# A change to a kernel

A Trainium2 kernel in raw Bass. Each change is traced through the code before it is run; then its result is given, and at the end why.

## The inputs

From the reference program:

~~~python
D_MODEL = 1024
BATCH = 1
SEQ = 512
DEPTH = 1
GRID_W = 64
CTX_LEN = 256
RET_HEADS = 4
RET_DK = 128
RET_DV = 128
RET_CHUNK = 128
WIN_HEADS = 8
WIN_KV_HEADS = 2
WIN_HEAD_DIM = 64
WINDOW = 128
WIN_BLOCK = 128
NA_HEADS = 8
NA_HEAD_DIM = 64
NA_ROWS_MAX = 8
NA_COLS = 16
N_EXPERTS = 16
EXPERT_HIDDEN = 1024
CAPACITY_FACTOR = 2
N_BRANCHES = 3
N_MOD = 6
ROPE_BASE = 10000.0
EPS = 1e-6
NEG_INF = -1e30
RET_QK = RET_HEADS * RET_DK
RET_V = RET_HEADS * RET_DV
WIN_Q = WIN_HEADS * WIN_HEAD_DIM
WIN_KV = WIN_KV_HEADS * WIN_HEAD_DIM
NA_W = NA_HEADS * NA_HEAD_DIM
IN_SPLITS = (('q_r', RET_QK), ('k_r', RET_QK), ('v_r', RET_V), ('g_r', RET_V),
             ('q_w', WIN_Q), ('k_w', WIN_KV), ('v_w', WIN_KV),
             ('q_n', NA_W), ('k_n', NA_W), ('v_n', NA_W),
             ('gates', N_BRANCHES * D_MODEL))
IN_COLS = 2 * RET_QK + 2 * RET_V + WIN_Q + 2 * WIN_KV + 3 * NA_W + N_BRANCHES * D_MODEL
KV_NAMES = ('k_r', 'v_r', 'k_w', 'v_w', 'k_n', 'v_n')
def setup_inputs(seed=0):
    out = dict(first_inputs(seed))
    for name, value in second_inputs(seed + 1).items():
        if name != "x":
            out[name + "_2"] = value
    return out
def setup_inputs(seed=0):
    import zlib
    import numpy as np
    out = dict(_drawn_inputs(seed))
    spreads = {}
    factors = {'b_mod': 2.985,
     'g_mix': 7.649,
     'g_ffn': 7.759,
     'ret_gn': 8.0,
     'win_sink': 8.0,
     'na_rpb': 8.0,
     'mla_q_norm_2': 8.0,
     'mla_kv_norm_2': 6.026,
     'gla_af_b_2': 5.416,
     'gla_ab_b_2': 5.725,
     'pool_scale_2': 4.481,
     'gla_af_w2_2': 3.973,
     'gla_ab_w2_2': 3.941,
     'gla_norm_2': 4.794}
    for name, (base, spread) in spreads.items():
        noise = np.random.default_rng([zlib.crc32(name.encode()), seed]).standard_normal(out[name].shape)
        drawn = base * np.exp(spread * noise) if base else spread * noise
        out[name] = jnp.asarray(drawn.astype(out[name].dtype))
    for name, factor in factors.items():
        out[name] = (out[name] * factor).astype(out[name].dtype)
    return out
~~~

## The kernel

This version passes the check below. Parts that the changes do not touch are left out, as marked.

~~~python
import concourse.bass as bass
from concourse import mybir
from contextlib import ExitStack
import numpy as np
P = 128
D = 1024
KT = D // P
CTX, SEQ = 256, 512
TOK = CTX + SEQ
TT = TOK // P
EPS = 1e-6
NE, CAP, FF = 16, 64, 1024
# ... lines 13 to 26 left out
LAYERS = (0, 1)
# ... lines 28 to 32 left out
def stream_plan():
    def cols(w, lead, name, c0, n):
        return [((name, t), w, lead, None, np.arange(c0 + t * P, c0 + t * P + P)) for t in range(n)]
# ... lines 36 to 41 left out
    def mod2(l, b):
        return rhs("mod_w_2", (l,), (("mod2", l), b), b * D, D, per=1)
# ... lines 44 to 55 left out
    for f in range(0, KT, 2):
        for b, w, rows in ((0, "w_ret", None), (1, "w_win", win_rows), (2, "w_na", None)):
            for g in (f, f + 1):
                c0 = B1["gates"] + b * D + g * P
# ... lines 60 to 75 stand in the diff
        small[0:16] = B2["af"] + np.arange(16)
        small[32:48] = B2["ab"] + np.arange(16)
        small[64:96] = B2["kr"] + np.arange(32)
        out.append((("small", l), w, (l,), None, small))
# ... lines 80 to 178 left out
        "t_count": np.broadcast_to(inv_count.reshape(1, -1), (P, 4 * TOK)).astype(f),
    }
# ... lines 181 to 186 stand in the diff
CHUNK_DECAYS_AT = (2, 1)
# ... lines 188 to 208 left out
def program(nc, dram, scratch, out):
# ... lines 210 to 227 left out
    with ExitStack() as ctx:
        def sbuf(name, cols):
            return ctx.enter_context(nc.sbuf_tensor(name, [P, cols], f32))
        with nc.sbuf_tensor("residual", [P, KT * TOK], f32) as R, nc.sbuf_tensor("hidden", [P, KT * TOK], f32) as H:
            R3, H3 = (a[:, :].rearrange("p (k t) -> p k t", k=KT) for a in (R, H))
# ... lines 233 to 235 left out
        with nc.sbuf_tensor("late_slots", [P, 4096], f32) as late:
# ... lines 237 to 245 left out
        with nc.sbuf_tensor("arena", [P, ARENA], f32) as arena:
            pass
        MRG = 9216
        with nc.sbuf_tensor("arena_head", [P, MRG + 8 * TOK], f32):
            with nc.sbuf_tensor("merged_low", [P, KT * TOK], f32r) as merged_low:
                pass
        arena_parts = ctx.enter_context(nc.sbuf_tensor("arena_parts", [P, ARENA], f32r))
        small = sbuf("small", 520)
        psum = ctx.enter_context(nc.psum_tensor("psum", [P, 8 * 512], f32))
        sems = {}
        def sem(name):
            if name not in sems:
                sems[name] = ctx.enter_context(nc.semaphore(name))
            return sems[name]
# ... lines 260 to 271 left out
        psum_full = sem("psum_full")
        group_no = {}
        def cols(*name):
            g = group_no[name]
            return psum[:, (g % 3) * 1024:(g % 3) * 1024 + 1024]
        def C(name, n=None):
            a, b = CCOL[name]
            return con[:, a:b]
        def Pm(name):
            a, b = PCOL[name]
            return par[:, a:b]
        def area(at, n):
            assert at + n <= ARENA, (at, n, ARENA)
            return arena[:, at:at + n]
        def split(ap, **kw):
            (k, v), = kw.items()
            return ap.rearrange(f"p ({k} n) -> p {k} n", **kw)
# ... lines 289 to 298 left out
        modA = split(small[:, 0:96], a=48)
        gmA = split(small[:, 96:112], a=KT)
        gmF = small[:, 112:120]
        cond = split(small[:, 120:136], a=KT)
# ... lines 303 to 308 stand in the diff
        rinv = small[:, 280:296]
        nsink = small[:, 296:304]
        lg = small[:, 304:312]
        lt1 = small[:, 312:320]
# ... lines 313 to 320 left out
        tick = small[:, 500:512]
        var = small[:, 436:460]
        rstd = small[:, 460:484]
        totals = {}
        class Eng:
# ... lines 326 to 330 left out
            def next(self, name, n=1):
                self.seen[name] = self.seen.get(name, 0) + n
                return sem(name), self.at(self.seen[name], name)
            def upto(self, name, total):
                self.seen[name] = max(total, self.seen.get(name, 0))
                return sem(name), self.at(total, name)
            def sig(self, name, n=1):
                self.made[name] = self.made.get(name, 0) + n
                self.last = (sem(name), self.made[name], name)
                return sem(name), n
            def read(self, *name):
                g = group_no[name]
                self.last = (psum_free[g % 3], g // 3 + 1, "slot")
                return psum_free[g % 3], 1
            def own(self):
                s, v, key = self.last
                return s, self.at(v, key)
            def written(self, *name):
                return psum_full, self.at(group_no[name] + 1, "groups")
            def taken(self, *name):
                g = group_no[name]
                return psum_free[g % 3], self.at(g // 3 + 1, "slot")
            def begin(self, it, per):
                self.it, self.per, self.start = it, per, (dict(self.seen), dict(self.made))
            def end(self, turns):
                seen, made = self.start
# ... lines 357 to 365 left out
        RET = 6144
# ... lines 367 to 396 left out
        mOUT = split(area(0, KT * TOK), a=KT)
# ... lines 398 to 421 left out
        modB = [split(Pm("bmod2" + str(l)), a=24) for l in LAYERS]
# ... lines 423 to 431 stand in the diff
        eHot = Hlo[:, :, :].rearrange("p k t -> p (k t)")[:, 0:4096].rearrange("p (t n) -> p t n", t=4)
        eHi, eLo = (split(arena_parts[:, at:at + 4096], a=4) for at in (XP, XP + 10240))
        ePG = split(arena_parts[:, XP + 4096:XP + 8192], a=PAIRS)
        eYhi, eYlo = arena_parts[:, XP + 8192:XP + 9216], arena_parts[:, XP + 9216:XP + 10240]
# ... lines 436 to 500 left out
        def _(pe):
            E = Eng(pe, "pe")
            state = dict(g=0, tile=0, owed=0, ended=0, token=0)
            def group(*name):
                g = state["g"]
                group_no[name] = g
                state["g"] += 1
                if g >= 3:
                    pe.wait_ge(psum_free[g % 3], E.at(g // 3, "slot"))
                return psum[:, (g % 3) * 1024:(g % 3) * 1024 + 1024]
            def mm(o, lhsT, rhs, start, stop):
                return nc.tensor.matmul(o, lhsT, rhs, start=start, stop=stop)
            def flip(o, a):
                return nc.tensor.transpose(o, a, C("ident")[0:a.shape[0], 0:a.shape[0]])
            def refill(ins):
                if state["owed"]:
                    ins.then_inc(sem("weights_used"), state["owed"])
                    state["owed"] = 0
# ... lines 519 to 563 left out
            def project_tokens(tiles, name):
                ps = [group(*name, p) for p in range(TT // 2)]
                for i, tile in enumerate(tiles):
# ... lines 567 to 578 left out
                    if i < len(tiles) - 1:
                        ins.then_inc(sem("token_tile_used"), 1)
                        state["token"] += 1
                        split_reader.append((sem("token_tile_used"), state["token"]))
# ... lines 583 to 589 stand in the diff
                for k in range(KT):
                    w = weights((name, b), k)
                    for g in range(4):
                        ins = mm(ps[32 * g:32 * g + 2, 0:256], c[:, k, :], w[:, g * 256:(g + 1) * 256],
                                 k == 0, k == KT - 1)
# ... lines 595 to 600 stand in the diff
                ps = group(name, "column", b)
                for f in range(KT):
                    ins = flip(ps[:, 2 * f:2 * f + 2], modRow[name, b][0:2, f * P:(f + 1) * P])
                    if free:
                        refill(ins)
                ins.then_inc(psum_full, 1)
            def token_sums(name, srcs, tiles):
                ps = group("stat", name)
                for i, src in enumerate(srcs):
                    for t in tiles:
# ... lines 611 to 616 stand in the diff
                    ins = mm(ps[:, t * P:(t + 1) * P], rstd[:, col + t:col + t + 1].to_broadcast([P, P]),
                             C("ident"), True, True)
                ins.then_inc(psum_full, 1)
            def statistics(name, tiles):
                pe.wait_ge(*E.next("squares_added", KT - 1))
                token_sums(name, [nRs], tiles)
                pe.wait_ge(*E.next("rstd_ready"))
                spread(name, 0, tiles)
# ... lines 625 to 629 left out
            def attention(name, score, value, pw):
# ... lines 631 to 639 left out
                def turn(i):
                    pe.wait_ge(*E.taken("S", name, i))
                    ps = group("T", name, i)
                    _, tiles = spans(name, us[i][2])
# ... lines 644 to 646 left out
                def outputs(m, part):
# ... lines 648 to 655 left out
                    _, tiles = spans(name, qi)
# ... lines 657 to 807 left out
            def win_score(ps, t, hh, qi):
                L, tiles = spans("win", qi)
# ... lines 810 to 848 left out
            pe.wait_ge(*E.next("retention_ready", 4))
# ... lines 850 to 855 stand in the diff
                pe.wait_ge(*E.next("ffn_hidden_ready"))
                for tt in range(4):
# ... lines 858 to 863 stand in the diff
                ps = group("HT", tt)
# ... lines 865 to 870 left out
            ps = group("affT")
            for tt in range(4):
# ... lines 873 to 880 stand in the diff
                ins = nc.tensor.transpose(ps[:, tt * NE:(tt + 1) * NE], eC[0:NE, tt * P:(tt + 1) * P],
                                          C("ident")[0:NE, 0:NE])
# ... lines 883 to 932 left out
            def pair(tag, named, j, following):
                g = state["g"] - 1
                def combine_step(e, k):
                    if e and k:
                        for f in range(k - 1, k if k < KT - 1 else KT):
                            if f == 0:
                                pe.wait_ge(psum_free[g % 3], E.at(g // 3 + 1, "slot"))
                            pe.wait_ge(*E.next("combined"))
                            for n, y in enumerate((eYhi, eYlo)):
                                ins = mm(psum[:, (6 + f % 2) * 512:(7 + f % 2) * 512], y[:, f * P:(f + 1) * P],
                                         arena_parts[:, bass.ds(j * SEQ + (XP + 4096 - SEQ), SEQ)], n == 0, n == 1)
                                if n == 0:
                                    refill(ins)
                            ins.then_inc(sem("combine_product"), 1)
                expert_product(tag, "exp_gate", named, eXE, after=combine_step)
                expert_product(tag, "exp_up", named, eXE)
# ... lines 949 to 954 stand in the diff
                    if f == 4:
# ... lines 956 to 968 left out
                    pe.wait_ge(sem("combined"), E.at(E.seen["combined"] + 1, "combined"))
# ... lines 970 to 1004 left out
            for q in range(4):
                ps = group("comb", q)
                for i in range(2):
                    f = 2 * q + i
                    for n, y in enumerate((eYhi, eYlo)):
# ... lines 1010 to 1029 stand in the diff
                    for t in range(2):
                        ps = group("decay", l, d, t)
                        for ci, (c0, n) in enumerate(ALL):
# ... lines 1033 to 1169 left out
                def mixing():
                    w = split(weights("pool_w", l)[:, 0:512], a=4)
                    for g in range(4):
                        pe.wait_ge(*E.next("pooled"))
                        ps = group("mixed", l, g)
                        for ci, (c0, n) in enumerate(own):
                            ins = mm(ps[:, ci * 512:ci * 512 + n], w[:, g, :], pO[:, g, c0:c0 + n], True, True)
                        ins.then_inc(psum_full, 1)
# ... lines 1178 to 1183 stand in the diff
            totals["groups"] = state["g"]
        @block.scalar
        def _(act):
            E = Eng(act, "act")
            act_ = nc.scalar.activation
            def square(src, k, view):
# ... lines 1190 to 1192 left out
                act_(view(dst), view(src[:, k, :]), ACT.Square).then_inc(*E.sig("squares_ready"))
                if k == KT - 1:
                    E.seen["squares_added"] += 3
            def squares(src, view=lambda a: a, before=None):
                for k in range(KT):
                    if before:
                        before(k)
                    square(src, k, view)
            def root(name, pick):
                act.wait_ge(*E.own())
                act_(tick[:, 7:8], C("eps"), ACT.Sqrt)
                act.wait_ge(*E.taken("stat", name))
                act_(pick(rstd), pick(var), ACT.Sqrt).then_inc(*E.sig("std_ready"))
            def pick_tokens(c0, n):
                return lambda a: a[:, c0:c0 + n]
# ... lines 1208 to 1225 left out
            def modulation_rows(name, b):
                act.wait_ge(*E.written(name, "row", b))
                ps = cols(name, "row", b)
                for g in range(4):
                    ins = act_(modRow[name, b][0:2, g * 256:(g + 1) * 256], ps[32 * g:32 * g + 2, 0:256], ACT.Copy)
                ins.then_inc(*E.read(name, "row", b))
# ... lines 1232 to 1248 left out
            def evac(name, dst, chunks=None, n=None, func=ACT.Copy, rows=(0, P), ahead=False, **kw):
# ... lines 1250 to 1253 left out
                src = ps[:, 0:n] if chunks is None else bank_view(ps, chunks)
                act_(dst, src, func, **kw).then_inc(*E.read(*name))
            def attention(name, pw, y, col0, sink=False, before=None):
# ... lines 1257 to 1259 left out
                def exps(i):
                    t, hh, qi = us[i]
                    L, _ = spans(name, qi)
# ... lines 1263 to 1409 left out
            act_(tick[:, 0:1], C("eps"), ACT.Copy).then_inc(*E.sig("act_stage_done"))
# ... lines 1411 to 1413 left out
            img = lambda a: a[:, CTX:TOK]
            for k in range(KT):
                if k < KT - 2:
                    high()
                act.wait_ge(*E.next("residual_ready"))
# ... lines 1419 to 1424 stand in the diff
            act.wait_ge(*E.next("pool_stage_done"))
# ... lines 1426 to 1433 left out
                ins.then_inc(*E.read("router", n))
# ... lines 1435 to 1441 stand in the diff
                for e in range(2):
                    rows = slice(64 * e, 64 * e + 64)
# ... lines 1444 to 1448 left out
            def pair(tag, following):
# ... lines 1450 to 1458 left out
                act_(eYhi, cols(tag, "exp_down"), ACT.Copy, scale=eGate).then_inc(*E.sig("expert_high"))
            with act.Fori(0, PAIRS - 1) as it:
# ... lines 1461 to 1480 stand in the diff
                act.wait_ge(*E.next("residual_saved", 16))
                shift_in(modB[l], 0, ALL)
# ... lines 1483 to 1534 left out
                def chunk_exps(c):
                    QI, QS, KS, _ = gChunk(c % 2)
# ... lines 1537 to 1545 left out
                for c in OWN_CHUNKS[l]:
# ... lines 1547 to 1555 left out
                    src = split(ps, b=2)[:, :, 0:256].rearrange("p b (t n) -> p t b n", t=2)
# ... lines 1557 to 1624 left out
        def _(dve):
            E = Eng(dve, "dve")
            V = nc.vector
            stt, tt_, ts_ = V.scalar_tensor_tensor, V.tensor_tensor, V.tensor_scalar
            def add_square(k, view=lambda a: a):
                dve.wait_ge(*E.next("squares_ready", 1 if k > 1 else 2))
                dve.wait_ge(*E.own())
                tt_(view(nRs), view(nRs), view(nSq[:, (k - 1) % 3, :]), ALU.add).then_inc(*E.sig("squares_added"))
            def add_squares(view=lambda a: a):
                for k in range(1, KT):
                    add_square(k, view)
# ... lines 1636 to 1638 left out
            def inverse_std(name, c0, n, size):
                dve.wait_ge(*E.written("stat", name))
                ps = cols("stat", name)
                ts_(var[:, c0:c0 + n], ps[:, c0:c0 + n], 1.0 / size, EPS, ALU.mult, ALU.add)\
                    .then_inc(*E.read("stat", name))
                inverse(c0, n)
            def spread_done(name):
                dve.wait_ge(*E.own())
                V.memset(tick[:, 3:4], 0.0).then_inc(*E.read("rstd", name))
# ... lines 1648 to 1654 left out
            def scale_and_part(name, gain):
                dve.wait_ge(*E.written("rstd", name))
                ps = cols("rstd", name)
                def low(k):
                    dve.wait_ge(*E.next("hidden_high"))
                    tt_(Hlo[:, k, :], H3[:, k, :], Hhi[:, k, :], ALU.subtract).then_inc(*E.sig("hidden_ready"))
                for k in range(KT):
                    stt(H3[:, k, 0:CTX], R3[:, k, 0:CTX], gain(k, 1), ps[:, 0:CTX], ALU.mult, ALU.mult)
                    stt(H3[:, k, CTX:TOK], R3[:, k, CTX:TOK], gain(k, 0), ps[:, CTX:TOK],
                        ALU.mult, ALU.mult).then_inc(*E.sig("scaled_ready"))
                    if k >= 2:
                        low(k - 2)
                spread_done(name)
                low(KT - 2)
                low(KT - 1)
# ... lines 1670 to 1684 left out
            def attention(name, pw, y, col0, sink=False):
# ... lines 1686 to 1688 left out
                def maxes(i):
                    t, hh, qi = us[i]
                    L, _ = spans(name, qi)
# ... lines 1692 to 1782 left out
            def modulation_add(name, b, mod, bias):
                dve.wait_ge(*E.written(name, "column", b))
                ps = cols(name, "column", b)
                tt_(mod[:, 8 * b:8 * b + 8, :], split(ps[:, 0:16], a=8), split(Pm(bias)[:, 16 * b:16 * b + 16], a=8),
                    ALU.add).then_inc(*E.read(name, "column", b))
                dve.wait_ge(*E.taken(name, "column", b))
            def gained(gm, mod, gain):
                stt(gm, mod[:, 8:16, :], 1.0, split(Pm(gain), a=KT), ALU.add, ALU.mult).then_inc(*E.sig("dve_step"))
                dve.wait_ge(*E.own())
# ... lines 1792 to 1797 stand in the diff
            tt_(lg, lt2, lt1, ALU.subtract).then_inc(*E.sig("dve_step"))
            dve.wait_ge(*E.own())
            ts_(lg[:, 4:8], lg[:, 4:8], -1.0, None, ALU.mult).then_inc(*E.sig("dve_step"))
# ... lines 1801 to 1879 left out
            V.tensor_copy(wKb[64:128, :], wK[64:128, :]).then_inc(*E.sig("dve_step"))
# ... lines 1881 to 1895 left out
            img = lambda a: a[:, CTX:TOK]
# ... lines 1897 to 1904 left out
                V.tensor_copy(tick[:, 4:5], R3[:, f, TOK - 1:TOK]).then_inc(*E.sig("residual_ready"))
# ... lines 1906 to 1935 left out
            for n in range(CAP // 8):
# ... lines 1937 to 1939 left out
                V.match_replace(b, top8[0:NE, :], a, -1.0).then_inc(*E.sig("dve_step"))
                dve.wait_ge(*E.own())
            ts_(eM[0:NE, :], eW[0:NE, (CAP // 8) % 2, :], 0.0, None, ALU.is_lt).then_inc(*E.sig("dve_step"))
            dve.wait_ge(*E.own())
            V.memset(eA[0:NE, :], 1.0).then_inc(*E.sig("dve_step"))
            dve.wait_ge(*E.own())
            V.tensor_tensor_scan(eC[0:NE, :], eA[0:NE, :], eM[0:NE, :], 0.0, ALU.mult, ALU.add).then_inc(*E.sig("dve_step"))
            dve.wait_ge(*E.own())
            tt_(eC[0:NE, :], eC[0:NE, :], eM[0:NE, :], ALU.mult).then_inc(*E.sig("dve_step"))
# ... lines 1949 to 1954 stand in the diff
            dve.wait_ge(*E.taken("pos"))
            slots = C("slots").unsqueeze(1).to_broadcast([P, NE, CAP])
# ... lines 1957 to 1971 left out
            set_gates()
# ... lines 1973 to 1980 stand in the diff
                dve.wait_ge(*E.own())
                V.tensor_copy(tick[:, 6:7], ps[:, 0:1]).then_inc(*E.read(*n))
            def pair(tag, following):
                for f in range(KT):
                    dve.wait_ge(*E.next("combine_product"))
                    stt(R3[:, f, CTX:TOK], psum[:, (6 + f % 2) * 512:(7 + f % 2) * 512], modA[:, 40 + f, 0:1],
                        R3[:, f, CTX:TOK], ALU.mult, ALU.add).then_inc(*E.sig("combined"))
                dve.wait_ge(*E.taken(tag, "exp_gate"))
                dve.wait_ge(*E.written(tag, "exp_up"))
                ps = cols(tag, "exp_up")
# ... lines 1991 to 1996 stand in the diff
                    .then_inc(*E.sig("hidden_first"))
# ... lines 1998 to 2013 left out
            for q in range(4):
                dve.wait_ge(*E.written("comb", q))
                ps = cols("comb", q)
                for i in range(2):
# ... lines 2018 to 2020 left out
                    if i == 0:
                        ins.then_inc(*E.sig("residual_ready"))
                    else:
# ... lines 2024 to 2041 stand in the diff
            for l in LAYERS:
# ... lines 2043 to 2062 stand in the diff
                        dve.wait_ge(*E.next("decay_abs"))
                        dve.wait_ge(*E.written("decay", l, d, t))
                        ps = cols("decay", l, d, t)
                        bias = Pm(("afb", "abb")[d] + L)[:, t:t + 1]
                        ts_(tok_view(gLM[:, 2 * d + t, :], ALL), bank_view(ps, ALL), bias, 0.0,
                                   ALU.add, ALU.min).then_inc(*E.read("decay", l, d, t))
# ... lines 2069 to 2076 left out
                        ins = V.tensor_tensor_scan(gB[:, a, sl], C("ones"), gLM[:, a, sl], 0.0,
                                                   ALU.mult, ALU.add)
# ... lines 2079 to 2096 left out
                def chunk_exponents(c):
                    QI, QS, KS, _ = gChunk(c % 2)
# ... lines 2099 to 2176 left out
                V.tensor_copy(v, ps[:, q0:q0 + qn]).then_inc(*E.sig("dve_step"))
# ... lines 2178 to 2249 left out
                def mixing():
                    for g in range(4):
# ... lines 2252 to 2255 left out
                        stt(y, bank_view(ps, own), Pm("pscale" + L)[:, g:g + 1], y, ALU.mult, ALU.mult).then_inc(*E.read("mixed", l, g))
# ... lines 2257 to 2262 stand in the diff
                ps = cols("rstd", ("post", l))
                for k in range(KT):
                    if l == 0:
                        stt(mOUT[:, k, 0:CTX], mOUT[:, k, 0:CTX], pgB[:, k, 1:2], ps[:, 0:CTX],
                            ALU.mult, ALU.mult)
# ... lines 2268 to 2273 stand in the diff
            G_ = nc.gpsimd
            pool.dma_start(par[:, :], dram["params"]).then_inc(sem("params_loaded"), 16)
            pool.dma_start(con[:, :], dram["consts"]).then_inc(sem("consts_loaded"), 16)
            pool.dma_start(R3, dram["acts"]).then_inc(sem("residual_loaded"), 16)
            pool.dma_start(rTab, dram["t_ret"]).then_inc(sem("ret_tables_loaded"), 16)
# ... lines 2279 to 2311 left out
            pool.dma_start(R3[:, :, CTX:TOK], dram["acts"][:, :, CTX:TOK]).then_inc(sem("residual_reloaded"), 16)
            pool.dma_start(R3[:, :, 0:CTX], dram["ctx2"]).then_inc(sem("ctx2_loaded"), 16)
            low(6)
            pool.wait_ge(*E.own())
            G_.memset(tick[:, 2:3], 0.0).then_inc(*E.sig("pool_stage_done"))
            pool.wait_ge(*E.next("act_stage_done"))
# ... lines 2318 to 2329 stand in the diff
                pool.wait_ge(*E.next("act_stage_done"))
                pool.wait_ge(*E.next("dve_stage_done"))
                pool.dma_start(area(MW, 1024), dram["t_mla"]).then_inc(sem("mla_tables_loaded"), 16)
                low(2)
                pool.wait_ge(*E.own())
                G_.memset(tick[:, 2:3], 0.0).then_inc(*E.sig("pool_stage_done"))
                pool.wait_ge(*E.next("act_stage_done"))
                pool.wait_ge(*E.next("dve_stage_done"))
                pool.dma_start(pCnt, dram["t_count"]).then_inc(sem("counts_loaded"), 16)
# ... lines 2339 to 2371 left out
                    ins.then_inc(*E.sig("pooled"))
# ... lines 2373 to 2382 stand in the diff
                        .then_inc(*E.sig("residual_updated"))
        @block.sync
        def _(sp):
            def load(u, s, used=None):
                if used is not None:
                    sp.wait_ge(sem("weights_used"), used)
                sp.dma_start(slot(s), dram["weights"][u, :, :]).then_inc(loaded[s], 16)
# ... lines 2390 to 2405 left out
            sp.wait_ge(sem("assigned"), 1)
# ... lines 2407 to 2412 left out
            for i in range(NSLOT):
                s = (e1 + i) % NSLOT
# ... lines 2415 to 2421 stand in the diff
                sp.wait_ge(loaded[s], 16 * slot_turns[s])
def tiled(a):
    return a.reshape(-1, P, a.shape[1]).transpose(1, 0, 2).reshape(P, -1)
# ... lines 2425 to 2427 left out
    for i, (name, w, lead, rows, cols) in enumerate(plan):
# ... lines 2429 to 2444 left out
def pack_params(x):
# ... lines 2446 to 2448 left out
    both = lambda a, b: np.stack([col(a), col(b)], 2).reshape(P, -1)
# ... lines 2450 to 2466 left out
def kernel(**inputs):
# ... lines 2468 to 2483 left out
    dram = {k[3:]: nc.dram_tensor(k, v.shape, f32, kind="ExternalInput").ap() for k, v in arrays.items()}
    out = nc.dram_tensor("out_x", (P, KT, SEQ), f32, kind="ExternalOutput").ap()
    dram["spill"] = nc.dram_tensor("spilled_projections", (FILLERS, P, TOK), f32, kind="Internal").ap()
    dram["values"] = nc.dram_tensor("neighbourhood_values", (SEQ, 512), f32, kind="Internal").ap()
    scratch = nc.dram_tensor("saved_residual", (P, KT, TOK), f32, kind="Internal").ap()
# ... lines 2489 to 2491 left out
~~~

## The check

Each version is built for the chip and then run in the instruction-level simulator with its race detector on. The run must end, and the outputs must be finite and agree with the reference within bounds. A version can fail by a data race, a semaphore race, a deadlock, NaN or inf, wrong values, a read of memory that it has not written, or a refusal by the build. The simulator fills memory that was never written with NaN and refuses most reads of bytes that still belong to an earlier tile.

## Change 1, to the kernel above

~~~diff
--- before.py
+++ after.py
@@ -60,16 +60,15 @@
                 out.append((("gate", b, g), "w_in", (0,), None, np.arange(c0, c0 + P)))
             out.append((("branch", b, f), w, (0,), rows, np.arange(f * P, f * P + 2 * P)))
     out += cols("w_out", (0,), "w_out", 0, KT)
-    out += mod2(0, 2)
+    out += mod2(0, 2) + mod2(1, 0)
     for j in range(PAIRS):
         for kind in ("exp_gate", "exp_up", "exp_down"):
             both = [rhs("w_" + kind, (0, 2 * j + e), (kind, j, e), 0, FF, per=1) for e in (0, 1)]
             out += [tile for k in range(KT) for tile in (both[0][k], both[1][k])]
-    out += mod2(1, 0) + mod2(1, 1)
     for l in LAYERS:
         w = "w_in_2"
         if l == 1:
-            out += mod2(1, 2)
+            out += mod2(1, 1) + mod2(1, 2)
         out += cols(w, (l,), ("gq", l), B2["gq"], 2) + cols(w, (l,), ("gk", l), B2["gk"], 2)
         out += rhs(w, (l,), ("gv", l), B2["gv"], 512)
         small = np.full(P, -1)
@@ -181,6 +180,7 @@
 GRID_ROWS, GRID_COLS = 8, 64
 IMG_CHUNKS = ((0, CTX), (CTX, SEQ))
 FILLERS = 13
+POOL_ADDS = 5
 FILL_DECAYS = (5, 8)
 FILL_KEYS = (1, 0)
 FILL_STATES = 2
@@ -303,6 +303,10 @@
         cond2 = split(small[:, 136:152], a=KT)
         gmB = split(small[:, 200:216], a=KT)
         pgB = split(small[:, 216:232], a=KT)
+        finalSquared = split(small[:, 152:168], a=KT)
+        gmC = small[:, 168:176]
+        rFinal = small[:, 176:180]
+        scaled = small[:, 180:184]
         negmax = small[:, 232:248]
         sums = small[:, 248:264]
         esink = small[:, 264:280]
@@ -423,9 +427,12 @@
         modRow = {("mod1", b): area(D * b if b < 2 else RET + 19200, D) for b in range(6)}
         modRow.update({(("mod2", 0), 0): area(WIN + 11008, D), (("mod2", 0), 1): area(AT2, D),
                        (("mod2", 0), 2): area(RET + 19200, D)})
-        modRow.update({(("mod2", 1), b): area(D * b, D) for b in range(3)})
+        modRow.update({(("mod2", 1), b): area(D * b if b else RET + 19200, D) for b in range(3)})
         nSq = split(area(ARENA - 4 * TOK, 3 * TOK), a=3)
         nRs = area(ARENA - TOK, TOK)
+        iSq = split(area(10240, KT * SEQ), a=KT)
+        cSq = split(H[:, 4096:4096 + KT * CTX], a=KT)
+        rSqs = split(area(12288, KT * TOK), a=KT)
         def attn_area(at):
             return split(area(at, 2 * TOK), a=2), split(area(at + 2 * TOK, 4 * TOK), a=4)
         XP = 0
@@ -583,7 +590,7 @@
                     else:
                         split_reader.append((psum_full, state["g"]))
                     done()
-            def modulation_sums(name, b, c):
+            def modulation_sums(name, b, c, each=lambda k: None):
                 ps = group(name, "row", b)
                 if state["owed"] and (name, b) != ("mod1", 1):
                     refill(mm(ps[0:2, 512:513], C("ident")[:, 0:2], C("ident")[:, 0:1], True, True))
@@ -595,6 +602,7 @@
                         if g == 0:
                             refill(ins)
                     done()
+                    each(k)
                 ins.then_inc(psum_full, 1)
             def modulation_turn(name, b, free=True):
                 pe.wait_ge(*E.taken(name, "row", b))
@@ -611,6 +619,13 @@
                         at = i * TT + t
                         ins = mm(ps[:, at:at + 1], src[:, t * P:(t + 1) * P], C("ones")[:, 0:1], True, True)
                 ins.then_inc(psum_full, 1)
+            def add_up(ps, k, src, tiles, weight, first=True):
+                for i, t in enumerate(tiles):
+                    n = weight.shape[1]
+                    ins = mm(ps[:, i * n:(i + 1) * n], src[:, k, t * P:(t + 1) * P], weight,
+                             k == 0 and i == 0, k == KT - 1 and i == len(tiles) - 1)
+                if k == KT - 1:
+                    ins.then_inc(psum_full, 1)
             def spread(name, col, tiles):
                 ps = group("rstd", name)
                 for t in tiles:
@@ -850,6 +865,7 @@
             merge(0, IMG, [split(Y, a=4) for Y in (YA, YB, YC)], (), src0=CTX)
             w_out(0, lambda f: ("w_out", f), IMG)
             statistics("ffn", range(2, TT))
+            modulation_sums(("mod2", 0), 2, cond2)
             pe.wait_ge(*E.next("router_loaded", 16))
             ps = [group("router", n) for n in range(2)]
             for k in range(KT):
@@ -858,6 +874,7 @@
                     at = (tt % 2) * 512
                     ins = mm(ps[tt // 2][:, at:at + NE], H3[:, k, CTX + tt * P:CTX + (tt + 1) * P], eWR[:, k, :],
                              k == 0, k == KT - 1)
+                    refill(ins)
                     if k == KT - 1 and tt % 2:
                         ins.then_inc(psum_full, 1)
             def hidden_turn(tt):
@@ -873,8 +890,9 @@
                 ins = flip(ps[0:NE, tt * P:(tt + 1) * P], aff[:, tt, :])
             ins.then_inc(psum_full, 1)
             hidden_turn(3)
-            modulation_sums(("mod2", 0), 2, cond2)
-            modulation_turn(("mod2", 0), 2, free=False)
+            modulation_turn(("mod2", 0), 2)
+            modulation_sums(("mod2", 1), 0, cond2)
+            modulation_turn(("mod2", 1), 0, free=False)
             pe.wait_ge(*E.next("slots_ready"))
             ps = group("pos")
             for tt in range(4):
@@ -949,6 +967,11 @@
                 if following is not None:
                     pe.wait_ge(*E.next("selected"))
                     gather(tag, eSel)
+                else:
+                    pe.wait_ge(*E.next("context_squares", KT))
+                    ps = group("stat", "context")
+                    for k in range(KT):
+                        add_up(ps, k, cSq, range(2), C("ones")[:, 0:1])
                 pe.wait_ge(*E.next("expert_hidden"))
                 ps = group(tag, "HF")
                 for f in range(KT):
@@ -1010,20 +1033,34 @@
                         ins = mm(ps[:, i * 512:(i + 1) * 512], y[:, f * P:(f + 1) * P], ePG[:, PAIRS - 1, :],
                                  n == 0, n == 1)
                 ins.then_inc(psum_full, 1)
-            modulation_sums(("mod2", 1), 0, cond2)
-            statistics("final", range(2, TT))
+            ps = group("stat", ("pre", 0))
+            for k in range(KT):
+                pe.wait_ge(*E.next("norm_squares"))
+                add_up(ps, k, iSq, range(4), finalSquared[:, k, :])
+            pe.wait_ge(*E.next("rstd_ready"))
+            spread(("pre", 0), 0, range(TT))
             for l in LAYERS:
                 own = ALL if l == 0 else IMG
-                modulation_sums(("mod2", 1), 1 + l, cond2)
-                statistics(("pre", l), range(TT))
+                if l == 1:
+                    modulation_sums(("mod2", 1), 1, cond2)
+                    modulation_turn(("mod2", 1), 1)
+                    opened = []
+                    def residual_sums(k):
+                        if k == 0:
+                            opened.append(group("stat", ("pre", 1)))
+                        pe.wait_ge(*E.next("norm_squares"))
+                        add_up(opened[0], k, rSqs, range(TT), C("ones")[:, 0:1])
+                    modulation_sums(("mod2", 1), 2, cond2, each=residual_sums)
+                    pe.wait_ge(*E.next("rstd_ready"))
+                    spread(("pre", 1), 0, range(TT))
                 for t in range(2):
                     project_tile((("gq", l), t), ("gq", l, t), own, first=t == 0)
                 for t in range(2):
                     project_tile((("gk", l), t), ("gk", l, t), ALL)
                 project_tokens([(("gv", l), i) for i in range(4)], ("gv", l))
                 project_tile(("small", l), ("small", l), ALL)
-                for b in range(2) if l == 0 else (2,):
-                    modulation_turn(("mod2", 1), b)
+                if l == 1:
+                    modulation_turn(("mod2", 1), 2)
                 w2 = weights("decay_w2", l)
                 pe.wait_ge(*E.taken("small", l))
                 for d in range(2):
@@ -1178,6 +1215,12 @@
                     done()
                     pe.wait_ge(*E.next("branches_ready", 4))
                 merge(("l", l), own, [YM, YP, YG], (l,), mixing=mixing)
+                if l == 0:
+                    ps = group("rstd", "final")
+                    for t in range(4):
+                        ins = mm(ps[:, t * P:(t + 1) * P], rFinal[:, t:t + 1].to_broadcast([P, P]), C("ident"),
+                                 True, True)
+                    ins.then_inc(psum_full, 1)
                 w_out(("l", l), lambda f: (("w_out", l), f), own)
                 statistics(("post", l), OWN_CHUNKS[l])
             assert state["tile"] == len(plan) and len(split_reader) == len(split_tiles)
@@ -1419,6 +1462,7 @@
                 square(R3, k, img)
             root("ffn", pick_tokens(2, 4))
             shift_in(modA, 24, IMG, parted=False)
+            modulation_rows(("mod2", 0), 2)
             act.wait_ge(*E.own())
             act_(tick[:, 0:1], C("eps"), ACT.Copy).then_inc(*E.sig("act_stage_done"))
             act.wait_ge(*E.next("dve_stage_done"))
@@ -1435,7 +1479,7 @@
             for tt in range(4):
                 act.wait_ge(*E.written("HT", tt))
                 act_(eHi[:, tt, :], cols("HT", tt), ACT.Copy).then_inc(*E.sig("turned_high"))
-            modulation_rows(("mod2", 0), 2)
+            modulation_rows(("mod2", 1), 0)
             evac(("first", "XE"), eXT, n=1024)
             def take_gates():
                 act.wait_ge(*E.next("pair_gates"))
@@ -1461,20 +1505,26 @@
                 E.begin(it, {"groups": 6, "slot": 2, "pair_gates": 1, "gate_set": 1})
                 pair("loop", it + 1)
                 E.end(PAIRS - 1)
+            act.wait_ge(*E.next("ctx2_loaded", 16))
+            for k in range(KT):
+                act_(cSq[:, k, :], R3[:, k, 0:CTX], ACT.Square).then_inc(*E.sig("context_squares"))
             pair("last", None)
-            squares(R3, img, before=lambda k: act.wait_ge(*E.next("residual_ready")))
-            root("final", pick_tokens(2, 4))
-            modulation_rows(("mod2", 1), 0)
+            for k in range(KT):
+                act.wait_ge(*E.next("residual_ready"))
+                act_(iSq[:, k, :], img(R3[:, k, :]), ACT.Square).then_inc(*E.sig("norm_squares"))
             for l in LAYERS:
                 own = ALL if l == 0 else IMG
                 view = (lambda a: a) if l == 0 else img
+                if l == 1:
+                    modulation_rows(("mod2", 1), 1)
+                    for k in range(KT):
+                        act.wait_ge(*E.next("residual_updated" if k < POOL_ADDS else "residual_updated_late"))
+                        act_(rSqs[:, k, :], R3[:, k, :], ACT.Square).then_inc(*E.sig("norm_squares"))
+                    modulation_rows(("mod2", 1), 2)
+                root(("pre", l), pick_tokens(0, TT))
                 if l == 0:
-                    act.wait_ge(*E.next("ctx2_loaded", 16))
-                    squares(R3, before=lambda k: act.wait_ge(*E.next("residual_ready")))
-                else:
-                    squares(R3, before=lambda k: act.wait_ge(*E.next("residual_updated")))
-                modulation_rows(("mod2", 1), 1 + l)
-                root(("pre", l), pick_tokens(0, TT))
+                    act.wait_ge(*E.next("second_variances"))
+                    act_(rstd[:, 8:12], var[:, 2:6], ACT.Sqrt).then_inc(*E.sig("std_ready"))
                 high_again()
                 high()
                 high()
@@ -1792,6 +1842,9 @@
             dve.wait_ge(*E.next("params_loaded", 16))
             dve.wait_ge(*E.next("consts_loaded", 16))
             ts_(nsink, Pm("sink"), -1.0, None, ALU.mult)
+            V.memset(finalSquared[:, :, 0:1], 1.0)
+            by_feature = lambda a: a.rearrange("p (a b) -> p a b", b=1)
+            tt_(finalSquared[:, :, 1:2], by_feature(Pm("gfinal")), by_feature(Pm("gfinal")), ALU.mult)
             dve.wait_ge(*E.next("decay_ln"))
             ts_(lt2, Pm("decay"), 0.0, None, ALU.min).then_inc(*E.sig("dve_step"))
             dve.wait_ge(*E.own())
@@ -1949,6 +2002,7 @@
             dve.wait_ge(*E.own())
             V.tensor_scalar_add(eC[0:NE, :], eC[0:NE, :], -1.0).then_inc(*E.sig("slots_ready"))
             modulation_add(("mod2", 0), 2, modB[0], "bmod20")
+            modulation_add(("mod2", 1), 0, modB[1], "bmod21")
             dve.wait_ge(*E.written("pos"))
             ps = cols("pos")
             V.tensor_copy(posn, split(ps[:, 0:4 * NE], a=4)).then_inc(*E.read("pos"))
@@ -1973,8 +2027,9 @@
             slots_turned(1)
             tokens("first", "XT")
             slots_turned(3)
-            for y in (eYhi, eYlo):
-                V.memset(y.bitcast(f32), 0.0).then_inc(*E.sig("combined"))
+            V.memset(eYhi.bitcast(f32), 0.0)
+            V.memset(eYlo.bitcast(f32), 0.0).then_inc(*E.sig("combined"))
+            V.memset(tick[:, 8:9], 0.0).then_inc(*E.sig("combined"))
             for n in [k for k in group_no if k[0] == "pad"]:
                 dve.wait_ge(*E.written(*n))
                 ps = cols(*n)
@@ -1991,6 +2046,10 @@
                 tt_(eHID[:, 0:512], eSG[:, 0:512], ps[:, 0:512], ALU.mult).then_inc(*E.sig("expert_hidden"))
                 tt_(eHID[:, 512:1024], eSG[:, 512:1024], ps[:, 512:1024], ALU.mult)\
                     .then_inc(*E.read(tag, "exp_up"))
+                if not following:
+                    dve.wait_ge(*E.written("stat", "context"))
+                    ts_(var[:, 0:2], cols("stat", "context")[:, 0:2], 1.0 / D, EPS, ALU.mult, ALU.add)\
+                        .then_inc(*E.read("stat", "context"))
                 dve.wait_ge(*E.next("hidden_turned"))
                 ps = cols(tag, "HF")
                 V.tensor_copy(eHF[:, 0:4, :].rearrange("p a n -> p (a n)"), ps[:, 0:512])\
@@ -2024,18 +2083,30 @@
                         ins.then_inc(*E.read("comb", q))
                         dve.wait_ge(*E.taken("comb", q))
                         V.tensor_copy(tick[:, 4:5], R3[:, f, TOK - 1:TOK]).then_inc(*E.sig("residual_ready"))
-                if q >= 2:
-                    add_square(2 * q - 3, img)
-                    add_square(2 * q - 2, img)
-            for k in range(KT - 3, KT):
-                add_square(k, img)
-            inverse_std("final", 2, 4, D)
-            dve.wait_ge(*E.written("rstd", "final"))
-            ps = cols("rstd", "final")
-            for k in range(KT):
-                stt(R3[:, k, CTX:TOK], R3[:, k, CTX:TOK], Pm("gfinal")[:, k:k + 1], ps[:, CTX:TOK],
-                    ALU.mult, ALU.mult).then_inc(*E.sig("residual_ready"))
-            spread_done("final")
+            gained(gmB, modB[0], "pre0")
+            tt_(by_feature(gmC), gmB[:, :, 0:1], by_feature(Pm("gfinal")), ALU.mult).then_inc(*E.sig("dve_step"))
+            dve.wait_ge(*E.own())
+            dve.wait_ge(*E.written("stat", ("pre", 0)))
+            both = split(cols("stat", ("pre", 0))[:, 0:8], a=4)
+            by_tile = lambda a: a.rearrange("p (a b) -> p a b", b=1)
+            V.tensor_copy(by_tile(scaled), both[:, :, 1:2])
+            ts_(by_tile(var[:, 2:6]), both[:, :, 0:1], 1.0 / D, EPS, ALU.mult, ALU.add)\
+                .then_inc(*E.read("stat", ("pre", 0)))
+            dve.wait_ge(*E.taken("stat", ("pre", 0)))
+            dve.wait_ge(*E.next("std_ready"))
+            V.reciprocal(rstd[:, 0:6], rstd[:, 0:6]).then_inc(*E.sig("dve_step"))
+            dve.wait_ge(*E.own())
+            tt_(scaled, scaled, rstd[:, 2:6], ALU.mult).then_inc(*E.sig("dve_step"))
+            dve.wait_ge(*E.own())
+            tt_(scaled, scaled, rstd[:, 2:6], ALU.mult).then_inc(*E.sig("dve_step"))
+            dve.wait_ge(*E.own())
+            ts_(var[:, 2:6], scaled, 1.0 / D, EPS, ALU.mult, ALU.add).then_inc(*E.sig("second_variances"))
+            V.tensor_copy(rFinal, rstd[:, 2:6]).then_inc(*E.sig("dve_step"))
+            dve.wait_ge(*E.own())
+            dve.wait_ge(*E.next("std_ready"))
+            V.reciprocal(rstd[:, 8:12], rstd[:, 8:12]).then_inc(*E.sig("dve_step"))
+            dve.wait_ge(*E.own())
+            tt_(rstd[:, 2:6], rFinal, rstd[:, 8:12], ALU.mult).then_inc(*E.sig("rstd_ready"))
             def post_gain(l):
                 tt_(pgB, modB[l][:, 16:24, :], split(Pm("post" + str(l)), a=KT), ALU.mult).then_inc(*E.sig("dve_step"))
                 dve.wait_ge(*E.own())
@@ -2043,20 +2114,18 @@
                 own = ALL if l == 0 else IMG
                 view = (lambda a: a) if l == 0 else (lambda a: a[:, CTX:TOK])
                 L = str(l)
-                gained(gmB, modB[l], "pre" + L)
                 if l == 0:
                     post_gain(l)
-                if l == 0:
                     dve.wait_ge(*E.next("ctx2_loaded", 16))
-                    dve.wait_ge(*E.next("residual_ready", 3 * KT))
-                add_squares()
-                inverse_std(("pre", l), 0, TT, D)
-                if l == 1:
-                    dve.wait_ge(*E.next("residual_updated", KT))
-                scale_and_part(("pre", l), lambda k, c: gmB[:, k, c:c + 1])
-                for b in range(2) if l == 0 else (2,):
-                    modulation_add(("mod2", 1), b, modB[1], "bmod21")
-                if l == 1:
+                    dve.wait_ge(*E.next("residual_ready", 2 * KT))
+                    scale_and_part(("pre", l), lambda k, c: gmB[:, k, 1:2] if c else gmC[:, k:k + 1])
+                else:
+                    modulation_add(("mod2", 1), 1, modB[1], "bmod21")
+                    gained(gmB, modB[l], "pre" + L)
+                    inverse_std(("pre", l), 0, TT, D)
+                    dve.wait_ge(*E.next("residual_updated", POOL_ADDS))
+                    scale_and_part(("pre", l), lambda k, c: gmB[:, k, c:c + 1])
+                    modulation_add(("mod2", 1), 2, modB[1], "bmod21")
                     post_gain(l)
                 for d in range(2):
                     for t in range(2):
@@ -2257,6 +2326,14 @@
                     dve.wait_ge(*E.taken("mixed", l, 3))
                     V.tensor_copy(tick[:, 5:6], YP[:, 3, TOK - 1:TOK]).then_inc(*E.sig("branches_ready", 4))
                 merge(("l", l), own, mixing)
+                dve.wait_ge(*E.next("residual_reloaded", 32 - 16 * l))
+                if l == 0:
+                    dve.wait_ge(*E.written("rstd", "final"))
+                    ps = cols("rstd", "final")
+                    for k in range(KT):
+                        stt(R3[:, k, CTX:TOK], R3[:, k, CTX:TOK], Pm("gfinal")[:, k:k + 1], ps[:, 0:SEQ],
+                            ALU.mult, ALU.mult)
+                    spread_done("final")
                 add_squares(view)
                 inverse_std(("post", l), *((0, TT) if l == 0 else (2, 4)), D)
                 dve.wait_ge(*E.written("rstd", ("post", l)))
@@ -2268,6 +2345,11 @@
                     stt(mOUT[:, k, CTX:TOK], mOUT[:, k, CTX:TOK], pgB[:, k, 0:1], ps[:, CTX:TOK],
                         ALU.mult, ALU.mult).then_inc(*E.sig("update_ready"))
                 spread_done(("post", l))
+                dve.wait_ge(sem("update_ready"), E.made["update_ready"])
+                for k in range(POOL_ADDS, KT):
+                    tt_(view(R3[:, k, :]), view(R3[:, k, :]), view(mOUT[:, k, :]), ALU.add)\
+                        .then_inc(*E.sig("residual_updated_late"))
+                dve.wait_ge(*E.own())
         @block.gpsimd
         def _(pool):
             E = Eng(pool, "pool")
@@ -2318,12 +2400,14 @@
             pool.wait_ge(*E.next("dve_stage_done"))
             pool.dma_start(eWR, dram["router"]).then_inc(sem("router_loaded"), 16)
             for l in LAYERS:
+                kept = slice(CTX, TOK) if l == 0 else slice(0, TOK)
                 if l == 0:
                     pool.wait_ge(*E.next("ctx2_loaded", 16))
-                    pool.wait_ge(*E.next("residual_ready", 3 * KT))
+                    pool.wait_ge(*E.next("residual_ready", 2 * KT))
                 else:
                     pool.wait_ge(*E.own())
-                pool.dma_start(scratch, R3).then_inc(sem("residual_saved"), 16)
+                    pool.wait_ge(*E.next("residual_updated_late", KT - POOL_ADDS))
+                pool.dma_start(scratch[:, :, kept], R3[:, :, kept]).then_inc(sem("residual_saved"), 16)
                 low(24)
                 pool.wait_ge(*E.own())
                 G_.memset(tick[:, 2:3], 0.0).then_inc(*E.sig("pool_stage_done"))
@@ -2373,10 +2457,12 @@
                 low(21 + 4 * len(parted(("l", l))))
                 pool.wait_ge(*E.written("gate", ("l", l), 2, KT - 1))
                 pool.wait_ge(*E.next("residual_saved", 16))
-                pool.dma_start(R3, scratch).then_inc(sem("residual_reloaded"), 16)
+                pool.dma_start(R3[:, :, kept], scratch[:, :, kept]).then_inc(sem("residual_reloaded"), 16)
+                if l == 0:
+                    pool.dma_start(R3[:, :, 0:CTX], dram["ctx2"]).then_inc(sem("residual_reloaded"), 16)
                 low(6)
-                pool.wait_ge(sem("residual_reloaded"), 16 * (l + 2))
-                for k in range(KT):
+                pool.wait_ge(sem("residual_reloaded"), 16 * (l + 3))
+                for k in range(POOL_ADDS):
                     pool.wait_ge(*E.next("update_ready"))
                     v = slice(0, TOK) if l == 0 else slice(CTX, TOK)
                     G_.tensor_tensor(R3[:, k, v], R3[:, k, v], mOUT[:, k, v], ALU.add)\
@@ -2415,7 +2501,9 @@
                 load(e1 + i, s, e1 - per + expert_order.index(s) + 1)
             in_turn(e1 + NSLOT, loads)
             for k in range(KT):
-                sp.wait_ge(sem("residual_updated"), KT + k + 1)
+                late = k >= POOL_ADDS
+                sp.wait_ge(sem("residual_updated_late" if late else "residual_updated"),
+                           KT - POOL_ADDS + k - POOL_ADDS + 1 if late else POOL_ADDS + k + 1)
                 sp.dma_start(out[:, k, :], R3[:, k, CTX:TOK]).then_inc(sem("output_written"), 16)
             sp.wait_ge(sem("output_written"), 16 * KT)
             for s in range(NSLOT + EXTRA):
~~~

### Trace

1. Hunks in order.
- Plan: tiles of `mod2(1, 0)` move before the experts, and `mod2(1, 1)` moves to layer 1.
- `POOL_ADDS = 5` is new.
- `small` columns 152 to 184 get `finalSquared`, `gmC`, `rFinal`, `scaled`.
- Arena: `modRow` for `("mod2", 1)` becomes 25344, 1024, 2048. `iSq` is 10240..14336, `rSqs` is 12288..18432, and `cSq` is H columns 4096..6144.
- PE: `each` hook, `add_up`, earlier modulation groups, context sums in the last pair, one combined stat group for `("pre", 0)`, interleaved sums for `("pre", 1)`, and a late `"final"` spread.
- ACT: squares for those groups, earlier row copies, and a second square root.
- DVE: gain setup, context variance, the two-variance chain, final scaling moved after merge, and three late residual adds.
- Pool: partial save and reload, `ctx2` reloaded, and five adds. Sync: output waits are split.

2. Plan order against PE. Before the experts PE runs `(0, 2)`, then `(1, 0)`. At `l == 1` it runs `(1, 1)`, then `(1, 2)`, then `gq`. The tile order agrees.

3. Do the start flags in `add_up` lose sums? For `("pre", 0)`, n = 2 and columns are 0..7 of one bank. Only k = 0, i = 0 starts. The Trainium skill's PSUM page says a start clears the bank's bits in the written quadrants, and a non-start write overwrites where the bit is clear. At k = 0, i = 1..3 overwrite; k = 1..7 add. The six columns of `("pre", 1)` behave alike. Closed by `k == 0 and i == 0`.

4. Are `psum_full` increments swapped with `each`? At k = 7 the stat matmuls are issued after the last row matmul. `ins.then_inc(psum_full, 1)` still attaches to the row's `ins`, which is earlier in the queue. PE matmuls complete in program order, so row group g counts before stat g+1.

5. Counts. `residual_ready` is now 8 (FFN) + 8 (comb) = 16, and DVE and Pool wait `2 * KT`. `norm_squares` has 8 per layer on both sides. `combined` still gets two increments. `residual_updated` gets 5 per layer and the late one 3. Sync at k = 0 waits 6, at k = 4 waits 10; for the late semaphore, k = 5 waits 3+0+1 = 4 and k = 7 waits 6. `residual_reloaded` starts with 1 DMA. Layer 0 adds two, giving 48 = 16*(0+3); layer 1 adds one, giving 64 = 16*(1+3). DVE's `32 - 16 * l` takes 32 then 16. If an earlier DVE line consumed the first 16, the totals are 48 and 64; that line is not printed.

6. Does `iSq` overwrite live expert data? `eYlo` ends at 10240 and `eLo` is 10240..14336. Its last gather precedes the last pair's products, while ACT waits for `residual_ready` from comb. Comb itself reads only 4096..10240. This is ordered.

7. `cSq` against `eHot`: `eHot` takes the first 4096 columns of `Hlo`, and `cSq` is H 4096..6144 after `ctx2_loaded`. DVE rewrites H3 only after `E.written("stat", "context")`. That reader is covered.

8. The variance chain. Context writes `var[:, 0:2]`, and `("pre", 0)` writes `var[:, 2:6]`. ACT's root waits `taken("stat", ("pre", 0))`. DVE then rewrites `var[:, 2:6]` only after `std_ready`. The second root waits `second_variances`, and `rstd[:, 8:12]` is waited for before its reciprocal. The algebra is r1 = 1/sqrt(mean x²+eps), then the variance of x·r1·g, then r1·r2 with gain gpre·g. That matches two norms in a row.

9. Layer 1's row copies. Where does `modRow[("mod2", 1), 1]` live? `area(D * b if b else RET + 19200, D)` with b = 1 gives 1024..2048. `mOUT = split(area(0, KT * TOK), a=KT)` covers 0..6144, tile k at 768k: tile 1 is 768..1536 and tile 2 is 1536..2304. The new row buffer therefore lies on `mOUT[:, 1]` and `mOUT[:, 2]`, on partitions 0 and 1.

10. Who still uses those tiles? At the end of layer 0 DVE writes `mOUT[:, k, CTX:TOK]` in place with `update_ready`, and Pool reads `mOUT[:, k, v]` for k = 0..4. ACT now enters `l == 1` with `modulation_rows(("mod2", 1), 1)` as its first act. Only afterwards does it wait `residual_updated` or `residual_updated_late` for each k. The removed form put `squares(R3, before=... residual_updated)` ahead of the layer 1 `modulation_rows`, so all eight adds had finished before the 2048..3072 buffer was written. That wait no longer precedes the first write.

11. Does another edge supply the order? The copy waits only `E.written(name, "row", b)`, i.e. `psum_full`. PE reaches that group right after `statistics(("post", 0))`, whose last group g is the spread. Row group g+1 waits for the slot of g-2, a group before the stat group, freed before the post scaling. `modulation_sums` then needs `cond2` and weight tiles. Sync loads are gated by `weights_used`, not by `update_ready` or `residual_updated`. DVE's `spread_done(("post", l))` frees slot g%3, which row g+1 does not use; the next group, the column, uses g+2. So nothing printed leads from Pool's add of k = 1 or 2, or DVE's scaling of them, to ACT's write. The left-out tail of ACT's layer body could hold a wait; the old code's wait at the head of layer 1 makes that unneeded there, and none shows.

12. Could the second buffer, 2048..3072 (mOUT tiles 2 and 3), be equally exposed? Its copy follows eight `residual_updated` or late waits, so it is ordered. `rSqs` at 12288 lies over the merged operands, which PE has finished before the post sums. Its tiles do not touch `mOUT`.

13. Row `(1, 0)` at 25344 shares bytes with `(0, 2)`. PE's turn of `(0, 2)` precedes the sums of `(1, 0)`, whose completion ACT awaits. That one is ordered.

14. Weighing. Counts, PSUM flags and the algebra hold up. The fault is the write of arena 1024..2048 by ACT at the head of layer 1, against Pool's reads and DVE's writes of `mOUT` tiles 1 and 2. Timing might leave the values intact, since eight weight tiles take a while, but no semaphore orders the pair. The forecast is a data race reported between the row copy and the residual update.

Verdict before the run: it fails with a data race (chance of passing: 24 in 100).

### Result

The version failed with a data race.

~~~text
RaceCondition: Single-core race (core 0)
WRITE(arena) without proper synchronization with prior op READ(arena) which is Pool instruction #208, but this WRITE is only synchronized with Pool instructions through #206.
Prior Instruction I-19259 :  PL TensorTensor wait:S[update_ready]>=2 out=[dt.float32@residual_set+768:[[6144, 128], [1, 768]]] in=[dt.float32@residual_set+768:[[6144, 128], [1, 768]], dt.float32@arena_set+768:[[26507, 128], [1, 768]]] op=AluOpType.add  update:S[residual_updated]++1
Current Instruction I-15161 : ACT Activation wait:S[psum_full]>=620 out=[dt.float32@arena_set+1024:[[26507, 2], [1, 256]]] in=[dt.float32@psum_set+1024:[[4096, 2], [1, 256]], 0, 1, 0] func=ActivationFunctionType.Copy 
~~~

## Trying a fix

Steps 9 to 11 found this fault. Pool instruction #208, waiting for `update_ready` at 2, reads `mOUT[:, 1]` from arena column 768; the ACT copy, waiting only for `psum_full` at 620, writes from 1024. A repair must hold ACT for three residual adds.

~~~diff
--- before.py
+++ after.py
@@ -1517,4 +1517,5 @@
                 view = (lambda a: a) if l == 0 else img
                 if l == 1:
+                    act.wait_ge(sem("residual_updated"), 3)
                     modulation_rows(("mod2", 1), 1)
                     for k in range(KT):
~~~

Row columns 1024 to 2048 touch only `mOUT` tiles 1 and 2. Count 3 follows Pool's adds of tiles 0 to 2, and each add follows DVE's `update_ready`, so both engines are ordered before the copy. Those adds need nothing from the row group, so no cycle arises, and the count kept by `E.next` is unchanged. The remaining risk is a later fault in layer 1 that the early stop hid. Chance of passing: 84 in 100.

The patched version failed with a data race.

~~~text
RaceCondition: Single-core race (core 0)
WRITE(arena) without proper synchronization with prior op READ(arena) which is Pool instruction #316, but this WRITE is only synchronized with Pool instructions through #315.
Prior Instruction I-19475 :  PL TensorTensor wait:S[update_ready]>=6 out=[dt.float32@residual_set+256:[[6144, 128], [1, 512]]] in=[dt.float32@residual_set+256:[[6144, 128], [1, 512]], dt.float32@arena_set+256:[[26507, 128], [1, 512]]] op=AluOpType.add  update:S[residual_updated]++1
[cut]
~~~

### A second try, on top of the first

The first try's cause held and its fault is gone: the run now reaches the final residual add. Pool #316 reads arena from 256 for 512 columns, `mOUT[:, 0, CTX:TOK]`, so this is layer 1 with k = 0. The message is cut before the writer; DVE's in-place scaling is likely. DVE signals `update_ready` eight times per layer, but the change's `for k in range(POOL_ADDS)` makes Pool consume only five. Layer 1 therefore starts at the printed `update_ready` 6, already met by layer 0, where 9 is needed. Step 5 missed this count. A repair must consume the three surplus signals before layer 1's adds. Pool's `else` branch already waits for three `residual_updated_late`, which follow all eight signals, so the count belongs there.

~~~diff
--- before.py
+++ after.py
@@ -2409,4 +2409,5 @@
                     pool.wait_ge(*E.own())
                     pool.wait_ge(*E.next("residual_updated_late", KT - POOL_ADDS))
+                    pool.wait_ge(*E.next("update_ready", KT - POOL_ADDS))
                 pool.dma_start(scratch[:, :, kept], R3[:, :, kept]).then_inc(sem("residual_saved"), 16)
                 low(24)
~~~

The added wait is for total 8, reached before the late adds, so it cannot block. Layer 1's five Pool waits become 9 to 13, each matching DVE's signal for that tile, and DVE makes 16 in all. The late DVE adds already wait for 16. What remains uncertain is the numerical comparison and the last output transfers, whose split counts agree on paper: 6 to 10 and 4 to 6. Chance of passing: 88 in 100.

The patched version passed the check.

The pass bears out both waits together. The first wait was run without the second and left the second fault; the second was not run without the first. The writer in the second message is cut, so that it is DVE's scaling is inferred, though Pool's printed wait for 6 and the pass fit the miscount. The patched version was not run on a chip. The patch cures both races. It gives up the overlap of the row copy with Pool's first three adds.

"A repair must hold ACT" is too strong: a row outside arena 0..6144 would also avoid `mOUT`. "must consume the three surplus signals" is too: waiting for the right totals suffices. "the final residual add" is layer 1's first, k = 0.

## Why change 1 failed

The first rule comes from the message: a write to `arena` must be ordered after another engine's earlier read of the same bytes. In the passing kernel `squares(R3, before=...)` took all eight `residual_updated` waits before that layer's row copy.

The second rule is that, where each tile has its own signal in a running count, a wait on that count protects a tile only if its total cannot be reached without that tile's signal. Before the change Pool took as many `update_ready` signals per layer as DVE made, so each wait named its own tile. With the shortened loop, layer 1's first three waits were already met, and the last two came three tiles early, so Pool could add `mOUT` before its scaling.

A chip could be harmed by both: the Trainium skill's architecture overview says engines run in parallel unless a semaphore orders them. Timing may spare the first.

The trace in hindsight. The verdict before the run was right, and steps 9 to 11 decided it. The result settles step 11's doubt about the left-out ACT tail: no sufficient wait stood there. Step 14 is false in "Counts, PSUM flags and the algebra hold up": step 5 never counted `update_ready`. The trace missed that second fault, which showed only once the first was gone; the patched version does not have it. Step 7 rested on the left-out base of `Hlo`, and step 5 on an unprinted first wait for `residual_reloaded`.

To carry over. When a loop that consumes a shared counter is shortened, recount its later waits against the producer's full total. When a scratch write is moved ahead of other waits, list what those waits protected at its byte range.
